# A change to a kernel

A Trainium2 kernel in raw Bass. Each change is traced through the code before it is run; then its result is given, and at the end why.

## The inputs

From the reference program:

~~~python
D_MODEL = 1024
BATCH = 1
SEQ = 1024
DEPTH = 1
DEC_BATCH = 1
DEC_SEQ = 256
PAST_LEN = 128
N_ATT_HEADS = 4
ATT_HEAD_DIM = 64
ATT_V_DIM = 2 * ATT_HEAD_DIM
ROT_DIM = ATT_HEAD_DIM // 4
ROPE_THETA = 500000.0
Q_BLOCK = 128
ATT_QK_W = N_ATT_HEADS * 2 * ATT_HEAD_DIM
ATT_V_W = N_ATT_HEADS * ATT_V_DIM
HY_WIDTH = 512
FILTER_EMB = 33
FILTER_HIDDEN = 64
DECAY_TARGET = 1e-2
FAST_DECAY_PCT = 0.3
SLOW_DECAY_PCT = 1.5
N_BRANCH = 2
IN_W = 2 * ATT_QK_W + ATT_V_W + 3 * HY_WIDTH + N_BRANCH * D_MODEL
N_MEM = 256
X_HEADS = 4
X_HEAD_DIM = D_MODEL // X_HEADS
N_EXPERTS = 16
EC_CAPACITY_FACTOR = 2
EXPERT_FF = 1024
EPS = 1e-6
kernel_name = "hybrid_diffattn_hyena_ec_encoder"
F32 = jnp.float32
~~~

The reference program's inputs, by name, type and shape:

~~~text
x_prompt: float32 [1, 1024, 1024]
x_sample: float32 [1, 256, 1024]
mem_prompt: float32 [1, 256, 1024]
mem_sample: float32 [1, 256, 1024]
norm_mix: float32 [1, 1024]
w_in: float32 [1, 1024, 5120]
lambda_q1: float32 [1, 64]
lambda_k1: float32 [1, 64]
lambda_q2: float32 [1, 64]
lambda_k2: float32 [1, 64]
subln: float32 [1, 128]
w_br_attn: float32 [1, 512, 1024]
hy_conv_w: float32 [1, 3, 1536]
hy_conv_b: float32 [1, 1536]
filt_w1: float32 [1, 33, 64]
filt_b1: float32 [1, 64]
filt_w2: float32 [1, 64, 64]
filt_b2: float32 [1, 64]
filt_w3: float32 [1, 64, 1024]
filt_freq: float32 [1, 64]
filt_bias: float32 [1, 512]
w_br_hyena: float32 [1, 512, 1024]
w_out: float32 [1, 1024, 1024]
norm_x: float32 [1, 1024]
norm_mem: float32 [1, 1024]
w_xq: float32 [1, 1024, 1024]
w_xkv: float32 [1, 1024, 2048]
w_xo: float32 [1, 1024, 1024]
norm_ffn: float32 [1, 1024]
w_router: float32 [1, 1024, 16]
w_exp_gate: float32 [1, 16, 1024, 1024]
w_exp_up: float32 [1, 16, 1024, 1024]
w_exp_down: float32 [1, 16, 1024, 1024]
norm_final: float32 [1024]
~~~

## The kernel

This version passes the check below. Parts that the changes do not touch are left out, as marked.

~~~python
from contextlib import ExitStack
import numpy as np
import concourse.bass as bass
from concourse import mybir
F32 = mybir.dt.float32
U32 = mybir.dt.uint32
BF16 = mybir.dt.bfloat16
ACT = mybir.ActivationFunctionType
ALU = mybir.AluOpType
AX = mybir.AxisListType
P = 128
D = 1024
KD = D // P
LP, LS = 1024, 256
T = LP + LS
NTP, NTS = LP // P, LS // P
NT = NTP + NTS
CHUNKS = [(0, 512), (512, 512), (1024, 256)]
HEADS, DH, DV = 4, 64, 128
ROT = DH // 4
HY = 512
HG = HY // P
EMB, FH = 33, 64
COL_K, COL_V, COL_HY = 512, 1024, 1536
# ... lines 25 to 27 left out
NE, FF = 16, 1024
CP, CS = 2 * LP // NE, 2 * LS // NE
CE = CP + CS
EPS = 1e-6
LAM_INIT = 0.2
PI_LOW = 3.1415925
INV_2PI = float(np.float32(1 / (2 * np.pi)))
TWO_PI_A = 6.28125
TWO_PI_B = float(2 * np.pi - 6.28125)
ROUND = 12582912.0
V_MIX, V_X, V_MEM, V_FFN = 0, 8, 16, 24
V_CW, V_CB, V_FB, V_SUB, V_FREQ, V_B1, V_B2 = 32, 68, 80, 84, 85, 86, 87
NV = 88
def shape_tables():
# ... lines 42 to 74 left out
    perm = np.zeros((P, P), f)
# ... lines 76 to 88 left out
class Count:
    def __init__(self, eng, sem):
        self.eng, self.sem, self.base, self.n = eng, sem, 0, 0
    def inc(self, ins):
        ins.then_inc(self.sem, 1)
        self.n += 1
    def value(self):
        return self.base + self.n
    def wait(self):
        self.eng.wait_ge(self.sem, self.base + self.n)
    def enter(self, i, per):
        self.start, self.per = self.base + self.n, per
        self.base, self.n = i * per + (self.start - per), 0
    def leave(self, passes):
# ... lines 103 to 110 stand in the diff
s_mm  smax_ready exp_ready  w_ready w_tr wt_ready pv_mm o_ready
 sub_sum sub_root sub_ready sub_tr at_ready
mg_in_0 mg_in_1 mg_mm mg_sig  m_ready wo_in xr_in wo_mm x1_ready
mem_in_0 mem_in_1 wxv_in_0 wxv_in_1 vm_mm vm_ready xb_in_0 xb_in_1 xb_mm q_ready xk_ready
xs_mm  xmax_ready xexp_ready  xp_ready xp_tr pt_ready xo_mm ot_ready
wx_in_0 wx_in_1 xo2_mm x2_ready acc_out acc_out_s hn_out_0 hn_out_1 wr_in rt_mm  rt_low rt_exp aff_ready aff_tr
# ... lines 117 to 119 left out
def encoder_kernel(nc, a, out_p, out_s):
    def rows_of(p, s, t, n):
        return (p if t < n else s)[(t % n) * P:(t % n + 1) * P, :]
    x_rows = [rows_of(a["x_prompt"][0], a["x_sample"][0], t, NTP) for t in range(NT)]
    out_rows = [rows_of(out_p[0], out_s[0], t, NTP) for t in range(NT)]
    mem_rows = [rows_of(a["mem_prompt"][0], a["mem_sample"][0], t, 2) for t in range(4)]
    w_in = a["w_in"][0]
# ... lines 127 to 129 left out
    with ExitStack() as ctx:
        sem = {n: ctx.enter_context(nc.semaphore(n)) for n in SEMS}
        arena = ctx.enter_context(nc.sbuf_tensor("arena", [P, 204 * 256], F32))
        PS = ctx.enter_context(nc.psum_tensor("banks", [P, 8, 512], F32))
        def at(kb, *dims):
            n = int(np.prod(dims))
            v = arena[:, int(kb * 256):int(kb * 256) + n]
            if len(dims) == 2:
                v = v.rearrange("p (a b) -> p a b", a=dims[0])
            if len(dims) == 3:
                v = v.rearrange("p (a b c) -> p a b c", a=dims[0], b=dims[1])
            return v
        def small(name, shape, dt=F32):
            return ctx.enter_context(nc.sbuf_tensor(name, shape, dt))
        vec, ident, perm = small("vec", [P, NV]), small("ident_sb", [P, P]), small("perm_sb", [P, P])
        ones, eps = small("ones", [P, 2]), small("eps", [P, 1])
        stat = small("stat", [P, 3, 16])
        invn = small("invn", [P, 2, HG])
        att = small("att", [P, 2, 4, 4])
        lam = small("lam", [P, 4])
        sub = small("sub", [P, 3, NT * HEADS])
        rw = small("rw", [P, KD, NE])
        idx_p, idx_s, idx_q = small("idx_p", [P, NE], U32), small("idx_s", [CS, NE], U32), small("idx_q", [P, NE], U32)
        gates = small("gates", [P, 2, NE])
        now_p, now_s = small("now_p", [P, 1], U32), small("now_s", [CS, 1], U32)
# ... lines 155 to 178 stand in the diff
        WT = [at(144 + 4 * i, KD, P) for i in range(2)]
        WQ, WK = at(160, KD, P), at(164, KD, P)
        QKRAW, RT = [at(168, T), at(173, T)], at(178, T)
        QK = [[at(100 + 5 * i, T) for i in range(3)], [at(184 + 5 * i, T) for i in range(3)]]
        LAMV = at(152, 4, DH)
        SQ = at(120, NT, HY)
        MT = at(60, KD, T)
        MGW = [(at(152 + 12 * b, KD, P), at(156 + 12 * b, KD, P), at(160 + 12 * b, HG, P), at(162 + 12 * b, HG, P))
# ... lines 187 to 213 left out
        FIN = [at(4 * t, D) for t in range(NT)]
        def blocked(dram, c0, n):
            return dram[:, bass.ds(c0, n)].rearrange("(k p) c -> p k c", p=P)
        def bank4(b):
            return PS[:, b, :].rearrange("p (a c) -> p a c", a=4)
        def wide(v, n):
            return v.unsqueeze(2).to_broadcast([v.shape[0], v.shape[1], n])
# ... lines 221 to 226 stand in the diff
            return (4 * q if q < 5 else 20 + 20 * (q - 5)) + 4
        DFT_ALL = 20 + 5 * 20
        N_MEM, N_X, N_FFN = NT, NT + 4, 2 * NT + 4
        NORMED = N_FFN + NT
        tiles = [slice(t * P, (t + 1) * P) for t in range(NT)]
        def keys(i):
            return (0, LP) if i < NTP else (LP, LS)
# ... lines 234 to 253 left out
        def roped(h, j):
            done = [part for job in TURN_JOBS[:j] for part, _ in job]
            return 3 * h + done.count(0), 6 * h + 2 * done.count(1)
# ... lines 257 to 264 stand in the diff
                sp.dma_start(VROW[row:row + r, :], v[0].rearrange("(r c) -> r c", c=P)).then_inc(sem["vec_in"], 16)
# ... lines 266 to 293 stand in the diff
            for g in range(HG):
                if g == 2:
                    sp.dma_start(WV, blocked(w_in, COL_V, HY)).then_inc(sem["wv_in"], 16)
                    sp.dma_start(COS, a["rope_cos"]).then_inc(sem["rope_in"], 16)
                    sp.dma_start(SIN, a["rope_sin"]).then_inc(sem["rope_in"], 16)
                if g >= 2:
                    sp.wait_ge(sem["hy_mm"], 3 * (2 * HG + g - 1))
                sp.dma_start(HYW[3 + g % 2], blocked(w_in, COL_HY + P * g, P)).then_inc(sem[f"hy_in_{g % 2}"], 16)
            sp.wait_ge(sem["inv_mm"], 3 * HG)
            for h in range(HEADS):
                if h:
                    sp.wait_ge(sem["qk_mm"], 5 * h)
                sp.dma_start(WQ, blocked(w_in, h * P, P)).then_inc(sem["wq_in"], 16)
                sp.dma_start(WK, blocked(w_in, COL_K + h * P, P)).then_inc(sem["wk_in"], 16)
            def merge_load(B, b):
                ga, gb, wa, wh = MGW[b]
                s = sem[f"mg_in_{b}"]
                sp.dma_start(ga, blocked(w_in, B * P + COL_GA, P)).then_inc(s, 16)
                sp.dma_start(gb, blocked(w_in, B * P + COL_GB, P)).then_inc(s, 16)
                sp.dma_start(wa, blocked(a["w_br_attn"][0], B * P, P)).then_inc(s, 16)
                sp.dma_start(wh, blocked(a["w_br_hyena"][0], B * P, P)).then_inc(s, 16)
# ... lines 315 to 319 left out
            sp.dma_start(perm[:, :], a["reverse"]).then_inc(sem["rev_in"], 16)
            sp.wait_ge(sem["s_mm"], 2 * UNITS)
            sp.dma_start(WO[1], blocked(a["w_out"][0], 512, 512)).then_inc(sem["wo_in"], 16)
            sp.wait_ge(sem["sub_ready"], 1)
            sp.dma_start(WO[0], blocked(a["w_out"][0], 0, 512)).then_inc(sem["wo_in"], 16)
# ... lines 325 to 331 left out
            sp.dma_start(X[:, 0:NTP, :], a["x_prompt"][0].rearrange("(t p) d -> p t d", p=P)).then_inc(sem["xr_in"], 16)
            sp.dma_start(X[:, NTP:NT, :], a["x_sample"][0].rearrange("(t p) d -> p t d", p=P)).then_inc(sem["xr_in"], 16)
            for m in (2, 3):
                sp.wait_ge(sem["xn_ready"], N_MEM + m - 1)
                sp.dma_start(MS[m % 2], mem_rows[m]).then_inc(sem[f"mem_in_{m % 2}"], 16)
            def xq_load(B, b):
                sp.dma_start(XQW[b], blocked(a["w_xq"][0], B * P, P)).then_inc(sem[f"xb_in_{b}"], 16)
                sp.dma_start(XKW[b], blocked(a["w_xkv"][0], B * P, P)).then_inc(sem[f"xb_in_{b}"], 16)
# ... lines 340 to 342 left out
            sp.dma_start(WXV[0], blocked(a["w_xkv"][0], D, 512)).then_inc(sem["wxv_in_0"], 16)
# ... lines 344 to 348 left out
            sp.dma_start(WXV[1], blocked(a["w_xkv"][0], D + 512, 512)).then_inc(sem["wxv_in_1"], 16)
            sp.wait_ge(sem["vm_mm"], 8)
            sp.dma_start(WXO[0], blocked(a["w_xo"][0], 0, 512)).then_inc(sem["wx_in_0"], 16)
            sp.wait_ge(sem["xs_mm"], NT)
            sp.dma_start(WXO[1], blocked(a["w_xo"][0], 512, 512)).then_inc(sem["wx_in_1"], 16)
            def expert_halves(e, first, which):
# ... lines 355 to 357 left out
                for n in which:
                    s, dst, w, c0 = halves[n]
# ... lines 360 to 369 left out
                sp.wait_ge(sem["xn_ready"], N_FFN + t + 1)
# ... lines 371 to 393 left out
        def _(pool):
            taps = Count(pool, sem["h_pool"])
            for r in range(NT):
                pool.wait_ge(sem["h_dve"], taps_at(r)[1])
                taps.inc(pool.tensor_tensor(SF[:, r, :], TAP[:, r % 2, 0, :], TAP[:, r % 2, 1, :], ALU.add))
                taps.inc(pool.tensor_tensor(DF[:, r, :], TAP[:, r % 2, 0, :], TAP[:, r % 2, 1, :], ALU.subtract))
            pool.wait_ge(sem["dft_mm"], 40)
# ... lines 401 to 419 left out
            def scatter(e, first):
# ... lines 421 to 428 left out
                pool.indirect_dma_start(acc, bass.IndirectOffsetOnAxis(ap=out_p_idx[:, 0:1], axis=0), YP, None,
                                        compute_op=ALU.add).then_inc(sem["scatter_p"], 16)
                pool.indirect_dma_start(acc_quarters, bass.IndirectOffsetOnAxis(ap=out_q_idx[:, 0:1], axis=0), YS, None,
                                        compute_op=ALU.add).then_inc(sem["scatter_s"], 16)
# ... lines 433 to 445 left out
        def _(pe):
            def product(out, pairs):
                for n, (l, r) in enumerate(pairs):
                    last = pe.matmul(out, l, r, start=(n == 0), stop=(n == len(pairs) - 1))
                return last
# ... lines 451 to 477 stand in the diff
                if q >= 2:
                    wait("dft_dve", dft_read(q - 2))
                for kind in (0, 2, 1, 3):
                    src = (even, odd)[kind % 2][kind // 2]
                    if j < 4:
                        pairs = [(FWD[:, kind, m, tiles[j]], src[:, 4 * (kind % 2) + m, :]) for m in range(4)]
# ... lines 484 to 533 stand in the diff
            loads = [3, 3]
            for g in range(HG):
# ... lines 536 to 542 stand in the diff
                else:
                    wait("inv_used", g)
                for odd in range(2):
                    product(PS[:, 3 + odd, :], [(KS[:, j, 2 * odd + s, tiles[g]], INV[:, 2 * odd + s, j, :])
                                                for s in range(2) for j in range(4)]).then_inc(sem["inv_mm"], 1)
                for odd in range(2):
                    last = product(PS[:, 5, odd * P:(odd + 1) * P],
                                   [(KS[:, 4, 2 * odd + s, tiles[g]], INVS[:, 2 * odd + s, :]) for s in range(2)])
                last.then_inc(sem["inv_mm"], 1)
            def project_job(h, j):
                if j == 0:
                    wait("wq_in", 16 * (h + 1))
                    wait("wk_in", 16 * (h + 1))
                    if h == 0:
                        wait("raw_ready", 3 * HG)
                        wait("inv_used", HG)
# ... lines 559 to 564 left out
                for n, (part, chunk) in enumerate(RAW_JOBS[j]):
                    c0, cn = CHUNKS[chunk]
                    last = product(PS[:, job_bank(h, j), n * cn:(n + 1) * cn],
                                   [((WQ, WK)[part][:, k, :], UT[:, k, c0:c0 + cn]) for k in range(KD)])
                last.then_inc(sem["qk_mm"], 1)
            def turn_job(h, j):
                wait("raw_qk", 5 * (h + 1))
                if h and j:
                    wait("q_roped", roped(h, j)[0])
                    wait("k_roped", roped(h, j)[1])
                for n, (part, chunk) in enumerate(TURN_JOBS[j]):
                    c0, cn = CHUNKS[chunk]
                    last = product(PS[:, job_bank(h, j), n * cn:(n + 1) * cn], [(perm[:, :], QKRAW[part][:, c0:c0 + cn])])
# ... lines 578 to 602 left out
            def values(u):
# ... lines 604 to 609 left out
                product(PS[:, 6, (u % 4) * P:(u % 4 + 1) * P],
                        [(WT[u % 2][:, m, :], V[:, k0 // P + m, tiles[h]]) for m in range(kn // P)]).then_inc(sem["pv_mm"], 1)
# ... lines 612 to 614 left out
            for t in range(NT):
                if t >= 2:
                    wait("v_ready", t - 1)
                product(PS[:, 6 + t % 2, :], [(UT[:, k, tiles[t]], WV[:, k, :]) for k in range(KD)]).then_inc(sem["v_mm"], 1)
# ... lines 619 to 795 left out
            wait("rev_in", 16)
            wait("sorted_ready", 1)
            product(PS[:, 2, 0:4 * NE], [(perm[:, :], SORTED.rearrange("p k h -> p (k h)"))]).then_inc(sem["reversed"], 1)
# ... lines 799 to 801 left out
            pe.transpose(PS[:, 4, 2 * NE:3 * NE], SLOT_V[:, CS:CS + P], ident[0:NE, 0:NE]).then_inc(sem["idx_tr"], 1)
# ... lines 803 to 828 left out
            def down(e, first, last_one):
# ... lines 830 to 832 left out
                for n in range(2):
                    wait(f"ed{n}", e * 16 + 16)
                    product(PS[:, 6 + n, :], [(HE[:, f, 0:CP], WD[n][:, f, :]) for f in range(FF // P)]).then_inc(sem["dn_mm"], 1)
# ... lines 836 to 851 left out
                down(e, False, False)
            gate_up(NE - 1, False)
# ... lines 854 to 875 stand in the diff
                if q:
                    steps.wait()
# ... lines 878 to 903 stand in the diff
            act.wait_ge(sem["pad_zero"], 11)
# ... lines 905 to 911 stand in the diff
                act.wait_ge(sem["qk_mm"], 5 * h + j + 1)
                if h and j == 0:
                    act.wait_ge(sem["q_roped"], 3 * h)
                    act.wait_ge(sem["k_roped"], 6 * h)
                for n, (part, chunk) in enumerate(RAW_JOBS[j]):
                    c0, cn = CHUNKS[chunk]
                    last = act.copy(QKRAW[part][:, c0:c0 + cn], PS[:, job_bank(h, j), n * cn:(n + 1) * cn])
# ... lines 919 to 928 left out
            def maps(u):
                before, groups = turned(u)
                for g in range(groups):
# ... lines 932 to 935 left out
                    act.copy(WT[u % 2][:, 4 * g:4 * g + m, :], bank4(4 + g)[:, 0:m, :]).then_inc(sem["wt_ready"], 1)
            for j in range(5):
                raw_out_job(0, j)
            for t in range(NT):
                act.wait_ge(sem["v_mm"], t + 1)
                act.copy(V[:, t, :], PS[:, 6 + t % 2, :]).then_inc(sem["v_ready"], 1)
# ... lines 942 to 949 left out
            act.activation(sub[:, 1, :], sub[:, 0, :], ACT.Sqrt, scale=1.0 / DV, bias=eps[:, 0:1]).then_inc(sem["sub_root"], 1)
            def gates_out(B, b, first):
                for n, (c0, cn) in enumerate(CHUNKS):
# ... lines 953 to 956 left out
                    for part in range(2):
                        act.activation(SG[:, s, part, 0:cn], PS[:, 4 * s + part, 0:cn], ACT.Sigmoid).then_inc(sem["mg_sig"], 1)
# ... lines 959 to 969 left out
            def queries_out(B, b):
                for n, (c0, cn) in enumerate(CHUNKS):
                    act.wait_ge(sem["xb_mm"], B * 4 + (n + 1))
                    act.copy(QX[:, bass.ds(B, 1), c0:c0 + cn].rearrange("p a n -> p (a n)"), PS[:, 4 * b + n, 0:cn]).then_inc(sem["q_ready"], 1)
# ... lines 974 to 987 left out
            for i in range(NT):
                if i + 1 < NT:
                    cross_exps(i + 1)
                for half in range(2):
                    act.wait_ge(sem["xp_tr"], 2 * i + half + 1)
                    if i >= 2:
                        act.wait_ge(sem["xo_mm"], 2 * (i - 1))
                    act.copy(PT[i % 2][:, 4 * half:4 * half + 4, :], bank4(4 + half)).then_inc(sem["pt_ready"], 1)
# ... lines 996 to 1012 left out
            fin = Count(act, sem["fin_act"])
            for t in range(NT):
# ... lines 1015 to 1018 left out
                fin.wait()
                fin.inc(act.activation(stat[:, 1, t:t + 1], stat[:, 0, t:t + 1], ACT.Sqrt, scale=1.0 / D, bias=eps[:, 0:1]))
# ... lines 1021 to 1095 stand in the diff
                dve.reciprocal(stat[:, 2, col], stat[:, 1, col]).then_inc(sem["root_rec"], 1)
                if q >= 2:
                    dve.wait_ge(sem["xn_tr"], 2 * (q - 1))
                if stored and q >= N_FFN + 2:
                    dve.wait_ge(sem[f"hn_out_{q % 2}"], 16 * ((q - N_FFN) // 2))
                dve.wait_ge(sem["root_rec"], q + 1)
                dve.tensor_scalar(XN[q % 2], src, stat[:, 2, col], None, ALU.mult).then_inc(sem["xn_ready"], 1)
            def rows_in(q, dst, t, gain):
                for half in range(2):
                    dve.wait_ge(sem["xn_tr"], 2 * q + half + 1)
                    g = vec[:, gain + 4 * half:gain + 4 * half + 4]
                    dve.tensor_tensor(dst[:, 4 * half:4 * half + 4, tiles[t]], bank4(6 + half), wide(g, P), ALU.mult).then_inc(sem["ut_ready"], 1)
            def norm_stage(q0, n, src, dst, gain, stored=False):
                scaled(q0, src(0), stored)
                for t in range(n):
# ... lines 1111 to 1118 stand in the diff
                col = [V_CW + 12 * k + channel_tile for k in range(3)]
                segs = ((1, 0, LP), (LP + 3, LP, LS))
                for off, o, n in segs:
                    conv.inc(dve.tensor_scalar(to[:, o:o + n], raw[:, off:off + n], vec[:, col[1]:col[1] + 1],
                                               vec[:, V_CB + channel_tile:V_CB + channel_tile + 1], ALU.mult, ALU.add))
                for k, shift in ((0, -1), (2, 1)):
                    for m, (off, o, n) in enumerate(segs):
                        conv.wait()
                        ins = dve.scalar_tensor_tensor(to[:, o:o + n], raw[:, off + shift:off + shift + n], vec[:, col[k]:col[k] + 1],
# ... lines 1128 to 1134 stand in the diff
                else:
# ... lines 1136 to 1143 stand in the diff
                for out, l, r, op in ((T0, A0, P0, ALU.mult), (T1, B0, Q0, ALU.mult), (T0, T0, T1, ALU.subtract),
                                      (T1, A0, Q0, ALU.mult), (A0, B0, P0, ALU.mult), (T1, T1, A0, ALU.add),
                                      (A0, A1, P1, ALU.mult), (B0, B1, Q1, ALU.mult), (A0, A0, B0, ALU.subtract),
                                      (B0, A1, Q1, ALU.mult), (A1, B1, P1, ALU.mult), (B0, B0, A1, ALU.add),
                                      (P0, T0, A0, ALU.add), (P1, T1, B0, ALU.subtract),
                                      (Q0, T0, A0, ALU.subtract), (Q1, T1, B0, ALU.add)):
                    spec.wait()
                    spec.inc(dve.tensor_tensor(out, l, r, op))
                spec.wait()
            for c0, c1 in ((0, 1), (LP + 1, LP + 3), (LP + LS + 3, LP + LS + 4)):
                dve.memset(RAW0[:, c0:c1], 0.0).then_inc(sem["pad_zero"], 1)
            dve.memset(stat[:, :, :], 0.0).then_inc(sem["pad_zero"], 1)
            hz = step
            for g in range(HG):
# ... lines 1158 to 1161 left out
                for odd in range(2):
                    for s, bank, c0, c1, o, n in ((0, 3 + odd, 0, 512, 0, LP), (1, 5, odd * P, (odd + 1) * P, LP, LS)):
                        dst = Z[:, g, o + odd:o + n:2]
                        ins = dve.scalar_tensor_tensor(dst, PS[:, bank, c0:c1], invn[:, s, g:g + 1], dst, ALU.mult, ALU.add)
                        if odd and s:
                            ins.then_inc(sem["inv_used"], 1)
# ... lines 1168 to 1177 left out
            dve.tensor_reduce(lam[:, 0:1], LAMV[:, 0, :], AX.X, ALU.add).then_inc(sem["lam_sum"], 1)
            dve.tensor_reduce(lam[:, 1:2], LAMV[:, 2, :], AX.X, ALU.add).then_inc(sem["lam_sum"], 1)
# ... lines 1180 to 1182 left out
            dve.tensor_scalar(lam[:, 0:1], lam[:, 0:1], -LAM_INIT, None, ALU.add).then_inc(sem["lam_ready"], 1)
            dve.wait_ge(sem["inv_mm"], 3 * HG)
# ... lines 1185 to 1190 left out
            def rotate(h, j):
                q, k0, k1 = QK[h % 2]
                dve.wait_ge(sem["pm_mm"], 5 * h + j + 1)
                for n, (part, chunk) in enumerate(TURN_JOBS[j]):
# ... lines 1195 to 1198 left out
                    c0, cn = CHUNKS[chunk]
                    cols, o = slice(c0, c0 + cn), c0 % LP
                    raw = QKRAW[part][:, cols]
# ... lines 1202 to 1257 left out
            for q in range(3 * HEADS):
                h, n = q // 3, q % 3
                c0, cn = CHUNKS[n]
# ... lines 1261 to 1460 left out
~~~

## The check

Each version is built for the chip and then run in the instruction-level simulator with its race detector on. The run must end, and the outputs must be finite and agree with the reference within bounds. A version can fail by a data race, a semaphore race, a deadlock, NaN or inf, wrong values, a read of memory that it has not written, or a refusal by the build. The simulator fills memory that was never written with NaN and refuses most reads of bytes that still belong to an earlier tile. The race detector takes semaphore waits and drains, with what follows from them, as order. Queue order serves between TensorE's matmuls and transposes, except in the row-tile case below; on another engine it does not order a compute instruction's write after an earlier compute instruction's read, whatever the distance. It also counts as data races, when nothing orders them, two engines on one PSUM bank and 32-partition quadrant, reads included; two matmuls from different row tiles of one tiling mode into one bank and quadrant; and two Pool instructions in which different Q7 cores both read or both write the same 16 partitions, the cores being counted from each operand's start partition. A wait on an engine's compute instruction covers its earlier compute instructions. Most reads of SBUF or PSUM bytes last written under another tensor's name are refused, padding included.

## Change 1, to the kernel above

~~~diff
--- before.py
+++ after.py
@@ -103,8 +103,8 @@
         assert self.n == self.per, (self.n, self.per)
         self.base, self.n = 0, self.start + passes * self.per
 SEMS = """dve_step vec_zero vec_in vec_tr vec_ready const_in rev_in feat_in decay_in fwd_in inv_in
-mlp_mm  arg_ready sin_ready h_mm h_dve tap_abs sums_ready h_pool norm_mm invn_ready
-dft_mm dft_act dft_dve x_in_0 x_in_1 x_in_2 norm_act root_rec xn_ready xn_tr ut_ready
+mlp_mm mlp_used arg_ready sin_ready h_mm h_dve tap_abs taps_sum sums_ready h_pool norm_mm invn_ready
+dft_mm dft_act dft_dve x_in_0 x_in_1 x_in_2 x_in_3 x_in_4 norm_act root_rec xn_ready xn_tr ut_ready
 hy_in_0 hy_in_1 hy_in_2 hy_mm raw_ready pad_zero  conv_done z_ready z_tr zt_ready
 inv_mm  inv_used hz_ready wv_in v_mm v_ready lam_in  lam_sum lam_exp lam_ready
 wq_in wk_in rope_in qk_mm raw_qk pm_mm  q_roped k_roped k_zero
@@ -155,24 +155,23 @@
         turn = small("turn", [P, 1])
         out_p_idx, out_q_idx = small("out_p_idx", [P, 1], U32), small("out_q_idx", [P, 1], U32)
         UT = at(0, KD, T)
-        SF, DF = at(0, NT, HY), at(20, NT, HY)
-        DEC = at(60, NT, HY)
-        KS = at(80, 5, 4, HY)
-        TAP = at(80, 2, 2, HY)
-        FWD, FWDS = at(120, 4, 4, 512), at(152, 4, P)
-        FEAT, W3F, H1, H2 = at(154, T), at(159, 2 * HY), at(163, T), at(168, T)
-        ARG, RND, W1F, W2F, VROW = at(173, T), at(178, T), at(183, P), at(183.5, P), at(184, P)
-        HACC, HAB = at(186, 2, HY), at(192, 4, HY).rearrange("p (r s) c -> p r s c", r=2)
-        XS = [at(182 + 4 * i, D) for i in range(3)]
+        XS = at(80, NT, D)
         XN = [at(194 + 4 * i, D) for i in range(2)]
         SQJ = at(202, D // 2).bitcast(BF16)
+        FEAT, H1, ARG, RND, H2 = at(60, T), at(65, T), at(70, T), at(75, T), at(140, T)
+        W3F, W1F, W2F, VROW = at(145, 2 * HY), at(149, P), at(149.5, P), at(150, P)
+        SF, DF = at(80, NT, HY), at(100, NT, HY)
+        DEC = at(120, NT, HY)
+        TAP, HAB, HACC = at(188, 2, 2, HY), at(196, 2, HY), at(200, 2, HY)
         Z = at(40, HG, T)
         ZT = at(60, NT, HY)
+        HYW = [at(154 + 4 * i, KD, P) for i in range(3)] + [at(60, KD, P), at(64, KD, P)]
         RAW, CX, CH = [at(166, LP + LS + 4), at(171.25, LP + LS + 4)], at(176.5, T), at(182, T)
         RAW0, CX0 = at(68, LP + LS + 4), at(73.25, T)
-        HYW = [at(154 + 4 * i, KD, P) for i in range(3)] + [at(60, KD, P), at(64, KD, P)]
-        TEF, TE, AB, TT = at(60, 2, HY), at(188, 2, HY), at(192, 4, HY), at(200, 2, HY)
-        INV, INVS = at(154, 4, 4, 512), at(186, 4, P)
+        FWD, FWDS = at(120, 4, 4, 512), at(152, 4, P)
+        KS = at(154, 5, 4, HY)
+        TEF, TE, AB, T0, T1 = at(194, 2, HY), at(80, 2, HY), at(194, 4, HY), at(84, HY), at(202, HY)
+        INV, INVS = at(86, 4, 4, 512), at(118, 4, P)
         V, AO, AT = at(80, NT, HY), at(60, NT, HY), at(100, HEADS, T)
         WV, COS, SIN = at(120, KD, HY), at(136, LP), at(140, LP)
         PP = [[at(120 + 8 * i + 4 * c, LP) for c in range(2)] for i in range(2)]
@@ -221,6 +220,12 @@
         def taps_at(r):
             before = 2 * r + (r > 0) + (r > NTP)
             return before + 2, before + 2 + (r in (0, NTP))
+        BESIDE = {(1, 0): [("layer", 0), ("layer", 1)], (1, 1): [("layer", 2)], (3, 0): [("turn", 0)],
+                  (3, 1): [("taps", 0)], (3, 2): [("taps", 1)],
+                  (4, 0): [("taps", 2)], (4, 1): [("taps", 3)], (4, 2): [("taps", 4)],
+                  (5, 0): [("taps", 5)], (5, 1): [("taps", 6)], (5, 2): [("turn", 1)],
+                  (6, 0): [("taps", 7)], (6, 1): [("taps", 8)], (6, 2): [("taps", 9)],
+                  (7, 1): [("norms", 0)], (7, 2): [("turn", 2)]}
         def taps_summed(r):
             return 2 * (r + 1) - 1 - (r >= NTP)
         def dft_read(q):
@@ -257,8 +262,14 @@
         block = ctx.enter_context(nc.Block())
         @block.sync
         def _(sp):
+            sp.dma_start(ident[:, :], a["ident"]).then_inc(sem["const_in"], 16)
+            def x_load(i):
+                x = a["x_prompt"] if 2 * i < NTP else a["x_sample"]
+                r = 2 * i * P - (0 if 2 * i < NTP else LP)
+                sp.dma_start(XS[:, 2 * i:2 * i + 2, :], x[0][r:r + 2 * P, :].rearrange("(t p) d -> p t d", p=P)
+                             ).then_inc(sem[f"x_in_{i}"], 16)
+            x_load(0)
             sp.wait_ge(sem["vec_zero"], 1)
-            n_vec = 0
             for row, v, r in ((V_MIX, a["norm_mix"], 8), (V_X, a["norm_x"], 8), (V_MEM, a["norm_mem"], 8),
                               (V_FFN, a["norm_ffn"], 8), (V_CB, a["hy_conv_b"], 12), (V_FB, a["filt_bias"], 4),
                               (V_SUB, a["subln"], 1)):
@@ -266,28 +277,29 @@
             sp.dma_start(VROW[V_CW:V_CW + 36, :], a["hy_conv_w"][0].rearrange("k (r c) -> (k r) c", c=P)).then_inc(sem["vec_in"], 16)
             for row, v in ((V_FREQ, a["filt_freq"]), (V_B1, a["filt_b1"]), (V_B2, a["filt_b2"])):
                 sp.dma_start(VROW[row:row + 1, 0:FH], v).then_inc(sem["vec_in"], 16)
-            sp.dma_start(ident[:, :], a["ident"]).then_inc(sem["const_in"], 16)
-            sp.dma_start(perm[:, :], a["perm"]).then_inc(sem["const_in"], 16)
+            for i in range(1, NT // 2):
+                x_load(i)
+            def hyena_load(b):
+                c0 = COL_HY + HY * (1 + b % 2) + P * (b // 2)
+                sp.dma_start(HYW[b % 3], blocked(w_in, c0, P)).then_inc(sem[f"hy_in_{b % 3}"], 16)
+            hyena_load(0)
             sp.dma_start(FEAT[0:EMB, :], a["feat"]).then_inc(sem["feat_in"], 16)
             sp.dma_start(W1F[0:EMB, 0:FH], a["filt_w1"][0]).then_inc(sem["feat_in"], 16)
             sp.dma_start(W2F[0:FH, 0:FH], a["filt_w2"][0]).then_inc(sem["feat_in"], 16)
             sp.dma_start(W3F[0:FH, :], a["filt_w3"][0]).then_inc(sem["feat_in"], 16)
+            hyena_load(1)
+            hyena_load(2)
             sp.dma_start(DEC, a["decay"]).then_inc(sem["decay_in"], 16)
+            sp.dma_start(perm[:, :], a["perm"]).then_inc(sem["const_in"], 16)
+            sp.dma_start(rw[:, :, :], blocked(a["w_router"][0], 0, NE)).then_inc(sem["wr_in"], 16)
+            for b in range(3, 2 * HG):
+                sp.wait_ge(sem["hy_mm"], 3 * (b - 2))
+                hyena_load(b)
+            sp.wait_ge(sem["h_mm"], NT)
+            sp.wait_ge(sem["h_dve"], taps_at(NT - 1)[1])
             sp.dma_start(FWD, a["fwd_p"]).then_inc(sem["fwd_in"], 16)
             sp.dma_start(FWDS, a["fwd_s"].rearrange("p a b c -> p (a b) c")).then_inc(sem["fwd_in"], 16)
-            sp.dma_start(rw[:, :, :], blocked(a["w_router"][0], 0, NE)).then_inc(sem["wr_in"], 16)
-            sp.wait_ge(sem["norm_mm"], 1)
-            for t in range(NT):
-                if t >= 3:
-                    sp.wait_ge(sem["xn_ready"], t - 2)
-                sp.dma_start(XS[t % 3], x_rows[t]).then_inc(sem[f"x_in_{t % 3}"], 16)
-            sp.wait_ge(sem["h_mm"], NT)
-            for b in range(2 * HG):
-                if b >= 3:
-                    sp.wait_ge(sem["hy_mm"], 3 * (b - 2))
-                c0 = COL_HY + HY * (1 + b % 2) + P * (b // 2)
-                sp.dma_start(HYW[b % 3], blocked(w_in, c0, P)).then_inc(sem[f"hy_in_{b % 3}"], 16)
-            sp.wait_ge(sem["z_ready"], HG)
+            sp.wait_ge(sem["dft_mm"], 20)
             sp.dma_start(INV, a["inv_p"]).then_inc(sem["inv_in"], 16)
             sp.dma_start(INVS, a["inv_s"].rearrange("p a b c -> p (a b) c")).then_inc(sem["inv_in"], 16)
             sp.wait_ge(sem["dft_mm"], 40)
@@ -451,27 +463,39 @@
             def wait(name, v):
                 pe.wait_ge(sem[name], v)
             wait("vec_in", 16 * 11)
-            wait("const_in", 32)
+            wait("const_in", 16)
             pe.transpose(PS[:, 0, 0:NV], VROW[0:NV, :], ident[0:NV, 0:NV]).then_inc(sem["vec_tr"], 1)
-            wait("feat_in", 64)
-            wait("vec_ready", 1)
-            for layer, (w, h) in enumerate(((W1F, FEAT), (W2F, H1))):
-                if layer:
-                    wait("sin_ready", 1)
-                for n, (c0, cn) in enumerate(CHUNKS):
-                    product(PS[:, n, 0:cn], [(w, h[:, c0:c0 + cn])]).then_inc(sem["mlp_mm"], 1)
-            wait("sin_ready", 2)
-            for r in range(NT):
-                if r >= 4:
-                    wait("h_dve", taps_at(r - 4)[0])
-                b = 2 * (r % 4)
-                product(PS[:, b, :], [(H2[:, tiles[r]], W3F[:, 0:HY])])
-                product(PS[:, b + 1, :], [(H2[:, tiles[r]], W3F[:, HY:2 * HY])]).then_inc(sem["h_mm"], 1)
-            wait("sums_ready", 1)
-            for s in range(2):
-                for g in range(HG):
-                    last = product(PS[:, 0, 4 * s + g:4 * s + g + 1], [(HACC[:, s, tiles[g]], ones[:, 0:1])])
-            last.then_inc(sem["norm_mm"], 1)
+            def turn_rows(q):
+                wait("xn_ready", q + 1)
+                for half in range(2):
+                    if q >= 1:
+                        wait("ut_ready", 2 * (q - 1) + half + 1)
+                    for k in range(4):
+                        last = pe.transpose(PS[:, 6 + half, k * P:(k + 1) * P], XN[q % 2][:, tiles[4 * half + k]], ident[:, :])
+                    last.then_inc(sem["xn_tr"], 1)
+            for t in range(NT):
+                turn_rows(t)
+            def filter_layer(layer, n):
+                c0, cn = CHUNKS[n]
+                w, h = ((W1F, FEAT), (W2F, H1))[layer]
+                if n == 2:
+                    wait("mlp_used", 3 * layer + 1)
+                product(PS[:, 6 + n % 2, 0:cn], [(w, h[:, c0:c0 + cn])]).then_inc(sem["mlp_mm"], 1)
+            def filter_taps(r):
+                if r == 0:
+                    wait("sin_ready", 2)
+                if r in (0, 7):
+                    wait("zt_ready", 3 if r == 0 else 6)
+                else:
+                    wait("h_dve", taps_at(r - 1)[0])
+                product(PS[:, 6, :], [(H2[:, tiles[r]], W3F[:, 0:HY])])
+                product(PS[:, 7, :], [(H2[:, tiles[r]], W3F[:, HY:2 * HY])]).then_inc(sem["h_mm"], 1)
+            def filter_norms():
+                wait("sums_ready", 1)
+                for s in range(2):
+                    for g in range(HG):
+                        last = product(PS[:, 6, 4 * s + g:4 * s + g + 1], [(HACC[:, s, tiles[g]], ones[:, 0:1])])
+                last.then_inc(sem["norm_mm"], 1)
             def dft(q, even, odd):
                 j = q % 5
                 b = 4 * (q % 2)
@@ -484,50 +508,53 @@
                     else:
                         pairs = [(FWDS[:, kind, :], src[:, NTP + kind % 2, :])]
                     product(PS[:, b + kind, :], pairs).then_inc(sem["dft_mm"], 1)
-            wait("h_pool", 2 * NT)
-            wait("fwd_in", 32)
-            wait("invn_ready", 1)
-            for q in range(5):
-                dft(q, (SF, DF), (SF, DF))
-            def turn_rows(q):
-                wait("xn_ready", q + 1)
-                for half in range(2):
-                    if q >= 1:
-                        wait("ut_ready", 2 * (q - 1) + half + 1)
-                    for k in range(4):
-                        last = pe.transpose(PS[:, 6 + half, k * P:(k + 1) * P], XN[q % 2][:, tiles[4 * half + k]], ident[:, :])
-                    last.then_inc(sem["xn_tr"], 1)
-            wait("dft_dve", dft_read(3))
-            for t in range(NT):
-                turn_rows(t)
-            def hyena_project(b, slot, arrived, first_bank):
-                wait(f"hy_in_{arrived[0]}", arrived[1])
-                for n, (c0, cn) in enumerate(CHUNKS):
-                    product(PS[:, first_bank + n, 0:cn], [(HYW[slot][:, k, :], UT[:, k, c0:c0 + cn]) for k in range(KD)]
-                            ).then_inc(sem["hy_mm"], 1)
+            def hyena_chunk(b, n, slot, first_bank):
+                c0, cn = CHUNKS[n]
+                product(PS[:, first_bank + n, 0:cn], [(HYW[slot][:, k, :], UT[:, k, c0:c0 + cn]) for k in range(KD)]
+                        ).then_inc(sem["hy_mm"], 1)
             def turn_z(g):
                 wait("z_ready", g + 1)
                 for part, (n0, n1) in enumerate(((0, 4), (4, 8), (8, 10))):
                     if part == 2:
                         wait("zt_ready", 3 * g + 1)
-                    elif g >= 1:
-                        wait("zt_ready", 3 * g if part == 0 else 3 * g - 1)
                     for r in range(n0, n1):
                         base, odd = (256 * (r % 4), r // 4) if r < NTP else (LP, r - NTP)
                         last = pe.transpose(PS[:, 6 + part % 2, (r - n0) * P:(r - n0 + 1) * P],
                                             Z[:, g, base + odd:base + 256:2], ident[:, :])
                     last.then_inc(sem["z_tr"], 1)
-            wait("dft_dve", dft_read(4))
+            wait("feat_in", 64)
             wait("ut_ready", 2 * NT)
+            for n in range(3):
+                filter_layer(0, n)
             for b in range(2 * HG):
+                wait(f"hy_in_{b % 3}", 16 * (b // 3 + 1))
                 if b >= 2:
                     wait("raw_ready", b - 1)
-                hyena_project(b, b % 3, (b % 3, 16 * (b // 3 + 1)), 3 * (b % 2))
-                if b >= 2 and b % 2 == 0:
-                    turn_z(b // 2 - 1)
+                for n in range(3):
+                    hyena_chunk(b, n, b % 3, 3 * (b % 2))
+                    for kind, r in BESIDE.get((b, n), []):
+                        if kind == "layer":
+                            wait("sin_ready", 1)
+                            filter_layer(1, r)
+                        elif kind == "taps":
+                            filter_taps(r)
+                        elif kind == "norms":
+                            filter_norms()
+                        else:
+                            if r == 1:
+                                wait("h_dve", taps_at(6)[0])
+                            if r == 2:
+                                wait("invn_ready", 1)
+                            turn_z(r)
+            wait("h_pool", 2 * NT)
+            wait("fwd_in", 32)
+            wait("raw_ready", 2 * HG)
+            wait("zt_ready", 9)
+            for q in range(5):
+                dft(q, (SF, DF), (SF, DF))
+            wait("dft_dve", dft_read(3))
             turn_z(HG - 1)
             wait("zt_ready", 3 * HG)
-            wait("raw_ready", 2 * HG)
             for q in range(5, 10):
                 dft(q, (ZT, ZT), (ZT, ZT))
             wait("dft_dve", dft_read(8))
@@ -536,7 +563,9 @@
                 loads[g % 2] += 1
                 if g >= 1:
                     wait("raw_ready", 2 * HG + g)
-                hyena_project(2 * HG + g, 3 + g % 2, (g % 2, 16 * loads[g % 2]), 0)
+                wait(f"hy_in_{g % 2}", 16 * loads[g % 2])
+                for n in range(3):
+                    hyena_chunk(2 * HG + g, n, 3 + g % 2, 0)
                 if g == 0:
                     wait("dft_dve", DFT_ALL)
                     wait("inv_in", 32)
@@ -854,22 +883,6 @@
             down(NE - 1, False, True)
         @block.scalar
         def _(act):
-            for layer, h in enumerate((H1, H2)):
-                act.wait_ge(sem["arg_ready"], layer + 1)
-                act.activation(h, ARG, ACT.Sin).then_inc(sem["sin_ready"], 1)
-            for r in range(NT):
-                act.wait_ge(sem["h_dve"], taps_at(r)[1])
-                if r >= 2:
-                    act.wait_ge(sem["dve_step"], 14 + taps_summed(r - 2))
-                act.activation(HAB[:, r % 2, :, :], TAP[:, r % 2, :, :], ACT.Abs).then_inc(sem["tap_abs"], 1)
-            def spectra(q):
-                for n, kind in enumerate((0, 2)):
-                    act.wait_ge(sem["dft_mm"], 4 * q + n + 1)
-                    if q >= 1:
-                        act.wait_ge(sem["dft_dve"], dft_read(q - 1))
-                    act.copy((TEF if q < 5 else TE)[:, n, :], PS[:, 4 * (q % 2) + kind, :]).then_inc(sem["dft_act"], 1)
-            for q in range(5):
-                spectra(q)
             steps = Count(act, sem["norm_act"])
             def normed(q, src):
                 col = q % 16
@@ -878,26 +891,50 @@
                 steps.inc(act.activation(SQJ, src, ACT.Square, accum_out=stat[:, 0, col:col + 1]))
                 steps.wait()
                 steps.inc(act.activation(stat[:, 1, col:col + 1], stat[:, 0, col:col + 1], ACT.Sqrt, scale=1.0 / D, bias=eps[:, 0:1]))
-            act.wait_ge(sem["pad_zero"], 7)
+            act.wait_ge(sem["vec_zero"], 1)
             for t in range(NT):
-                act.wait_ge(sem[f"x_in_{t % 3}"], 16 * (t // 3 + 1))
-                normed(t, XS[t % 3])
-            def raw_out(b, raw, first_bank):
-                for n, off in enumerate((1, 513, LP + 3)):
-                    cn = CHUNKS[n][1]
-                    act.wait_ge(sem["hy_mm"], 3 * b + n + 1)
-                    last = act.copy(raw[:, off:off + cn], PS[:, first_bank + n, 0:cn])
-                last.then_inc(sem["raw_ready"], 1)
+                act.wait_ge(sem[f"x_in_{t // 2}"], 16)
+                normed(t, XS[:, t, :])
+            def sines(layer):
+                act.wait_ge(sem["arg_ready"], layer + 1)
+                act.activation((H1, H2)[layer], ARG, ACT.Sin).then_inc(sem["sin_ready"], 1)
+            def magnitudes(r):
+                act.wait_ge(sem["h_dve"], taps_at(r)[1])
+                if r >= 1:
+                    act.wait_ge(sem["taps_sum"], taps_summed(r - 1))
+                act.activation(HAB, TAP[:, r % 2, :, :], ACT.Abs).then_inc(sem["tap_abs"], 1)
+            def spectra(q):
+                for n, kind in enumerate((0, 2)):
+                    act.wait_ge(sem["dft_mm"], 4 * q + n + 1)
+                    if q >= 1:
+                        act.wait_ge(sem["dft_dve"], dft_read(q - 1))
+                    act.copy((TEF if q < 5 else TE)[:, n, :], PS[:, 4 * (q % 2) + kind, :]).then_inc(sem["dft_act"], 1)
+            def raw_chunk(b, n, raw, first_bank):
+                off, cn = (1, 513, LP + 3)[n], CHUNKS[n][1]
+                act.wait_ge(sem["hy_mm"], 3 * b + n + 1)
+                ins = act.copy(raw[:, off:off + cn], PS[:, first_bank + n, 0:cn])
+                if n == 2:
+                    ins.then_inc(sem["raw_ready"], 1)
             def z_out(g):
                 for part, (n0, n1) in enumerate(((0, 4), (4, 8), (8, 10))):
                     act.wait_ge(sem["z_tr"], 3 * g + part + 1)
                     act.copy(ZT[:, n0:n1, tiles[g]], bank4(6 + part % 2)[:, 0:n1 - n0, :]).then_inc(sem["zt_ready"], 1)
+            sines(0)
+            act.wait_ge(sem["pad_zero"], 7)
             for b in range(2 * HG):
                 if b >= 2:
                     act.wait_ge(sem["conv_done"], b - 1)
-                raw_out(b, RAW[b % 2], 3 * (b % 2))
-                if b >= 2 and b % 2 == 0:
-                    z_out(b // 2 - 1)
+                for n in range(3):
+                    raw_chunk(b, n, RAW[b % 2], 3 * (b % 2))
+                    for kind, r in BESIDE.get((b, n), []):
+                        if kind == "taps":
+                            magnitudes(r)
+                        elif kind == "turn":
+                            z_out(r)
+                        elif (kind, r) == ("layer", 2):
+                            sines(1)
+            for q in range(5):
+                spectra(q)
             z_out(HG - 1)
             for q in range(5, 10):
                 spectra(q)
@@ -905,7 +942,8 @@
             for g in range(HG):
                 if g >= 1:
                     act.wait_ge(sem["conv_done"], 2 * HG + g)
-                raw_out(2 * HG + g, RAW0, 0)
+                for n in range(3):
+                    raw_chunk(2 * HG + g, n, RAW0, 0)
             act.wait_ge(sem["lam_sum"], 2)
             act.activation(lam[:, 2:4], lam[:, 0:2], ACT.Exp).then_inc(sem["lam_exp"], 1)
             def raw_out_job(h, j):
@@ -1021,75 +1059,18 @@
         @block.vector
         def _(dve):
             dve.memset(VROW, 0.0)
-            dve.memset(at(154, 30 * 256), 0.0)
-            dve.memset(ones[:, :], 1.0)
-            dve.memset(eps[:, :], EPS).then_inc(sem["vec_zero"], 1)
-            dve.wait_ge(sem["vec_tr"], 1)
-            dve.tensor_copy(vec[:, :], PS[:, 0, 0:NV]).then_inc(sem["vec_ready"], 1)
-            dve.wait_ge(sem["vec_ready"], 1)
-            c = step = Count(dve, sem["dve_step"])
-            for layer, vb in enumerate((V_B1, V_B2)):
-                if layer:
-                    dve.wait_ge(sem["sin_ready"], 1)
-                for n, (c0, cn) in enumerate(CHUNKS):
-                    dve.wait_ge(sem["mlp_mm"], 3 * layer + n + 1)
-                    c.inc(dve.tensor_scalar(ARG[:, c0:c0 + cn], PS[:, n, 0:cn], vec[:, vb:vb + 1], vec[:, V_FREQ:V_FREQ + 1],
-                                            ALU.add, ALU.mult))
-                c.wait()
-                c.inc(dve.tensor_scalar(RND, ARG, INV_2PI, ROUND, ALU.mult, ALU.add))
-                c.wait()
-                c.inc(dve.tensor_scalar(RND, RND, ROUND, None, ALU.subtract))
-                for part in (TWO_PI_A, TWO_PI_B):
-                    c.wait()
-                    c.inc(dve.scalar_tensor_tensor(ARG, RND, -part, ARG, ALU.mult, ALU.add))
-                c.wait()
-                dve.tensor_scalar(ARG, ARG, PI_LOW, -PI_LOW, ALU.min, ALU.max).then_inc(sem["arg_ready"], 1)
-            c = Count(dve, sem["h_dve"])
-            dve.wait_ge(sem["decay_in"], 16)
-            for r in range(NT):
-                dve.wait_ge(sem["h_mm"], r + 1)
-                if r >= 2:
-                    dve.wait_ge(sem["h_pool"], 2 * (r - 1))
-                c.wait() if r else None
-                for side in range(2):
-                    c.inc(dve.tensor_tensor(TAP[:, r % 2, side, :], PS[:, 2 * (r % 4) + side, :], DEC[:, r, :], ALU.mult))
-                assert c.value() == taps_at(r)[0]
-                c.wait()
-                if r in (0, NTP):
-                    c.inc(dve.memset(TAP[0:1, r % 2, 1, :], 0.0))
-                    c.wait()
-                assert c.value() == taps_at(r)[1]
-                into = HACC[:, r // NTP, :]
-                dve.wait_ge(sem["tap_abs"], r + 1)
-                if r in (0, NTP):
-                    step.inc(dve.tensor_tensor(into, HAB[:, r % 2, 0, :], HAB[:, r % 2, 1, :], ALU.add))
-                else:
-                    for side in range(2):
-                        step.wait()
-                        step.inc(dve.tensor_tensor(into, HAB[:, r % 2, side, :], into, ALU.add))
-            step.wait()
-            dve.memset(lam[:, :], 0.0).then_inc(sem["sums_ready"], 1)
-            dve.wait_ge(sem["norm_mm"], 1)
-            dve.reciprocal(invn[:, :, :].rearrange("p a b -> p (a b)"), PS[:, 0, 0:2 * HG]).then_inc(sem["invn_ready"], 1)
+            dve.memset(eps[:, :], EPS)
+            dve.memset(FEAT, 0.0)
+            dve.memset(at(145, 5 * 256), 0.0)
+            dve.memset(ones[:, :], 1.0).then_inc(sem["vec_zero"], 1)
             for raw in RAW:
                 for c0, c1 in ((0, 1), (LP + 1, LP + 3), (LP + LS + 3, LP + LS + 4)):
                     dve.memset(raw[:, c0:c1], 0.0).then_inc(sem["pad_zero"], 1)
             dve.memset(att[:, :, :, :], 0.0).then_inc(sem["pad_zero"], 1)
-            spec = Count(dve, sem["dft_dve"])
-            def butterflies(q, to):
-                b = 4 * (q % 2)
-                dve.wait_ge(sem["dft_act"], 2 * q + 2)
-                dve.wait_ge(sem["dft_mm"], 4 * q + 4)
-                te = TEF if q < 5 else TE
-                spec.inc(dve.tensor_tensor(to[0], te[:, 0, :], PS[:, b + 1, :], ALU.add))
-                spec.inc(dve.tensor_tensor(to[1], te[:, 0, :], PS[:, b + 1, :], ALU.subtract))
-                spec.inc(dve.tensor_tensor(to[2], PS[:, b + 3, :], te[:, 1, :], ALU.add))
-                spec.inc(dve.tensor_tensor(to[3], PS[:, b + 3, :], te[:, 1, :], ALU.subtract))
-                assert spec.value() == dft_read(q)
-            for q in range(5):
-                if q:
-                    spec.wait()
-                butterflies(q, [KS[:, q, m, :] for m in range(4)])
+            dve.wait_ge(sem["vec_tr"], 1)
+            dve.tensor_copy(vec[:, :], PS[:, 0, 0:NV]).then_inc(sem["vec_ready"], 1)
+            dve.wait_ge(sem["vec_ready"], 1)
+            step = Count(dve, sem["dve_step"])
             def scaled(q, src, stored):
                 dve.wait_ge(sem["norm_act"], 2 * q + 2)
                 col = slice(q % 16, q % 16 + 1)
@@ -1111,8 +1092,50 @@
                     if t + 1 < n:
                         scaled(q0 + t + 1, src(t + 1), stored)
                     rows_in(q0 + t, dst, t, gain)
-            dve.wait_ge(sem["dft_mm"], 20)
-            norm_stage(0, NT, lambda t: XS[t % 3], UT, V_MIX)
+            norm_stage(0, NT, lambda t: XS[:, t, :], UT, V_MIX)
+            def angles(layer):
+                c, vb = step, (V_B1, V_B2)[layer]
+                if layer:
+                    dve.wait_ge(sem["sin_ready"], 1)
+                for n, (c0, cn) in enumerate(CHUNKS):
+                    dve.wait_ge(sem["mlp_mm"], 3 * layer + n + 1)
+                    dve.tensor_scalar(ARG[:, c0:c0 + cn], PS[:, 6 + n % 2, 0:cn], vec[:, vb:vb + 1], vec[:, V_FREQ:V_FREQ + 1],
+                                      ALU.add, ALU.mult).then_inc(sem["mlp_used"], 1)
+                dve.wait_ge(sem["mlp_used"], 3 * layer + 3)
+                c.inc(dve.tensor_scalar(RND, ARG, INV_2PI, ROUND, ALU.mult, ALU.add))
+                c.wait()
+                c.inc(dve.tensor_scalar(RND, RND, ROUND, None, ALU.subtract))
+                for part in (TWO_PI_A, TWO_PI_B):
+                    c.wait()
+                    c.inc(dve.scalar_tensor_tensor(ARG, RND, -part, ARG, ALU.mult, ALU.add))
+                c.wait()
+                dve.tensor_scalar(ARG, ARG, PI_LOW, -PI_LOW, ALU.min, ALU.max).then_inc(sem["arg_ready"], 1)
+            taps, sums = Count(dve, sem["h_dve"]), Count(dve, sem["taps_sum"])
+            def decayed(r):
+                if r == 0:
+                    dve.wait_ge(sem["decay_in"], 16)
+                else:
+                    taps.wait()
+                dve.wait_ge(sem["h_mm"], r + 1)
+                if r >= 2:
+                    dve.wait_ge(sem["h_pool"], 2 * (r - 1))
+                for side in range(2):
+                    taps.inc(dve.tensor_tensor(TAP[:, r % 2, side, :], PS[:, 6 + side, :], DEC[:, r, :], ALU.mult))
+                assert taps.value() == taps_at(r)[0]
+                taps.wait()
+                if r in (0, NTP):
+                    taps.inc(dve.memset(TAP[0:1, r % 2, 1, :], 0.0))
+                    taps.wait()
+                assert taps.value() == taps_at(r)[1]
+                into = HACC[:, r // NTP, :]
+                dve.wait_ge(sem["tap_abs"], r + 1)
+                if r in (0, NTP):
+                    sums.inc(dve.tensor_tensor(into, HAB[:, 0, :], HAB[:, 1, :], ALU.add))
+                else:
+                    for side in range(2):
+                        sums.wait()
+                        sums.inc(dve.tensor_tensor(into, HAB[:, side, :], into, ALU.add))
+                assert sums.value() == taps_summed(r)
             conv, done = step, Count(dve, sem["conv_done"])
             def short_conv(b, raw, to, channel_tile):
                 dve.wait_ge(sem["raw_ready"], b + 1)
@@ -1128,7 +1151,7 @@
                                                        to[:, o:o + n], ALU.mult, ALU.add)
                         (done if k == 2 and m == 1 else conv).inc(ins)
                 done.wait()
-            for b in range(2 * HG):
+            def hyena_input(b):
                 g = b // 2
                 if b % 2 == 0:
                     short_conv(b, RAW[0], CX, HG + g)
@@ -1136,8 +1159,37 @@
                     short_conv(b, RAW[1], CH, 2 * HG + g)
                     dve.tensor_tensor(Z[:, g, :], CX, CH, ALU.mult).then_inc(sem["z_ready"], 1)
                     dve.wait_ge(sem["z_ready"], g + 1)
+            angles(0)
+            hyena_input(0)
+            angles(1)
+            hyena_input(1)
+            hyena_input(2)
+            for b, tiles_before in ((3, (0, 1)), (4, (2, 3, 4)), (5, (5, 6)), (6, (7, 8))):
+                for r in tiles_before:
+                    decayed(r)
+                hyena_input(b)
+            decayed(9)
+            sums.wait()
+            dve.memset(lam[:, :], 0.0).then_inc(sem["sums_ready"], 1)
+            dve.wait_ge(sem["norm_mm"], 1)
+            dve.reciprocal(invn[:, :, :].rearrange("p a b -> p (a b)"), PS[:, 6, 0:2 * HG]).then_inc(sem["invn_ready"], 1)
+            hyena_input(7)
+            spec = Count(dve, sem["dft_dve"])
+            def butterflies(q, to):
+                b = 4 * (q % 2)
+                dve.wait_ge(sem["dft_act"], 2 * q + 2)
+                dve.wait_ge(sem["dft_mm"], 4 * q + 4)
+                te = TEF if q < 5 else TE
+                spec.inc(dve.tensor_tensor(to[0], te[:, 0, :], PS[:, b + 1, :], ALU.add))
+                spec.inc(dve.tensor_tensor(to[1], te[:, 0, :], PS[:, b + 1, :], ALU.subtract))
+                spec.inc(dve.tensor_tensor(to[2], PS[:, b + 3, :], te[:, 1, :], ALU.add))
+                spec.inc(dve.tensor_tensor(to[3], PS[:, b + 3, :], te[:, 1, :], ALU.subtract))
+                assert spec.value() == dft_read(q)
+            for q in range(5):
+                if q:
+                    spec.wait()
+                butterflies(q, [KS[:, q, m, :] for m in range(4)])
             A0, A1, B0, B1 = (AB[:, m, :] for m in range(4))
-            T0, T1 = TT[:, 0, :], TT[:, 1, :]
             for q in range(5, 10):
                 butterflies(q, [A0, A1, B0, B1])
                 P0, P1, Q0, Q1 = (KS[:, q - 5, m, :] for m in range(4))
~~~

### Trace

1. The diff, in order.
 - SEMS adds mlp_used, taps_sum, x_in_3 and x_in_4.
 - The arena is remapped: XS 80–120 KB, SF/DF 80–120, DEC 120–140, TAP 188–196, HAB 196–200, HACC 200–204, KS 154–194, INV 86–118, ZT 60–80 over FEAT/H1/ARG/RND.
 - BESIDE places filter work between projections.
 - SP: ident and x loads go first; perm and rw go later; FWD and INV get new gates.
 - PE: `const_in` falls from 32 to 16; the filter uses banks 6 and 7.
 - ACT and DVE follow the new order; PS[:, 6] feeds invn.

2. Space and initial bytes. XS is 10·4 KB = 40 KB, ending at 120. KS is 40 KB, ending at 194. T1 ends at 204, the arena size. `at(145, 5 * 256)` zeroes 145–150, which is W3F, W1F and W2F; VROW (150–150.5) and FEAT have their own memsets. All precede the ones memset that increments vec_zero, and SP waits for vec_zero before loading them. The zero padding is preserved.

3. x loads. i=4 gives r = 8·128−1024 = 0 of x_sample, rows 0–255. Each load has its own semaphore x_in_i, waited at 16, so five in-flight loads cannot satisfy each other's waits.

4. Can z_out(0) overwrite ARG (70–75) while ACT's Sin still reads it? Part 1 writes rows 4–7, at 68–76 KB. sines(1) is issued at BESIDE (1,1), before raw_chunk(1,2), whose copy gives raw_ready 2. PE at b=3 executes `wait("raw_ready", b - 1)` = 2 before turn_z(0), so z_tr carries Sin's completion. H1 and FEAT reads are PE's own, before z_tr. RND is covered by z_ready from DVE.

5. PSUM banks 6 and 7. filter_layer(0,2) takes bank 6 after mlp_used 1; layer 1 follows sin_ready 1, hence all of angles(0); layer (1,2) waits for mlp_used 4. turn 0 needs z_ready 1, which follows angles(1). taps 0 and 7 wait for zt_ready 3 and 6; other taps wait for h_dve of r−1. turn 1 waits for taps_at(6)[0], and turn 2 for invn_ready. Before dft, raw_ready 8 and zt_ready 9 free every bank. turn_z(3) follows dft_read(3), the last reader of banks 4–7. Each handover has its wait.

6. Circular waits? At b=1, ACT's sines(1) needs angles(1), after hyena_input(0), which needs only raw_ready 1. At b=3, PE needs raw_ready 2; taps 0 needs z_out(0); DVE runs decayed(0) and (1) after hyena_input(2), whose raw_ready 3 is earlier. At b=6, ACT needs conv_done 5, from hyena_input(4) after taps 2–4. Tap 9 at (6,2) follows raw_chunk(6,2), so hyena_input(6) can run before decayed(9). At b=7, norms need decayed(9), and hyena_input(7) comes after invn. pad_zero reaches 6+1 = 7, later 11. No cycle.

7. Tap buffers. decayed(2) rewrites TAP[0] after h_pool 2, both Pool reads of r=0, and tap_abs was already waited on. HAB is single: magnitudes(r) waits for taps_sum of r−1. taps_at(0) = (2,3) and taps_at(1) = (5,5), matching the increments. Pool's SF/DF writes over XS follow DVE's h_dve, and DVE had consumed norm_act and XS.

8. Later overlays. FWD replaces DEC, H2, W3F and VROW after h_mm 10 and the last h_dve. KS writes follow dft_mm, itself after h_pool 20 and raw_ready 8. AB over TEF: ACT's spectra(5) waited for dft_read(4) and DVE waits for dft_act 12, so q=4's TEF reads are finished. INV follows dft_mm 20. HYW counts: hy_in_0 gets loads 0, 3 and 6, so loads=[3,3] then waits for 64, consistent.

9. const_in. SP issues `sp.dma_start(ident[:, :], a["ident"]).then_inc(sem["const_in"], 16)` first, and later `sp.dma_start(perm[:, :], a["perm"]).then_inc(sem["const_in"], 16)`. Between them SP waits only for vec_zero. The old PE wait took both increments, 32. The new line is `wait("const_in", 16)`. Can perm's increments help meet it? The Trainium skill's DMA page says that a DMA's engines post their +1s independently, that completion is not FIFO per issuing engine, and that two DMAs in flight on one semaphore can fill each other's count. So 16 may consist partly of perm's increments while ident is still landing.

10. Does another wait fix it? PE's preceding `wait("vec_in", 16 * 11)` covers other DMAs. SP's issue of perm depends on no PE progress and no const_in value: the hyena loads before perm are b=0..2, and the first hy_mm wait comes after perm. Nothing printed orders perm's increment after PE's wait. Feat, decay and x loads lie between in issue, but issue order is not completion order. The suspicion stands.

11. A consequence: perm is read in turn_job (`perm[:, :]`), formerly covered by the wait for 32. No printed line now waits for const_in 32. Lines 559–564 and 578–602 are not visible, and no added line supplies it. That read is met much later than step 9.

12. Weighing. The remapping, banks and interleaving close. The fault met first is the wait for 16 on a semaphore that two unordered in-flight DMAs increment; it is independent of timing for a detector that works from order. The perm read ranks after it. The remaining doubt is whether the detector treats DMAs of one issuing queue as finishing in order, in which case both would be accepted. The forecast is a semaphore race on const_in.

Verdict before the run: it fails with a semaphore race (chance of passing: 32 in 100).

### Result

The version failed with a semaphore race.

~~~text
SemaphoreRace: SP (I-78) increments semaphore 105:const_in from 16 to 32 and is not ordered after PE (I-506)'s wait for it >= 16, which can be met by SP (I-52) (incremented it to 16) and also by this update: on hardware the wait may pass after either.
~~~

## Trying a fix

Step 9 found this fault. SP (I-52) is the `ident` load and SP (I-78) the `perm` load, both on `const_in`; PE (I-506) is `wait("const_in", 16)`. Ordering `perm` after that wait through `vec_tr` cures it, and a wait for 32 is put ahead of step 11's `perm` read.

~~~diff
--- before.py
+++ after.py
@@ -291,4 +291,5 @@
             hyena_load(2)
             sp.dma_start(DEC, a["decay"]).then_inc(sem["decay_in"], 16)
+            sp.wait_ge(sem["vec_tr"], 1)
             sp.dma_start(perm[:, :], a["perm"]).then_inc(sem["const_in"], 16)
             sp.dma_start(rw[:, :, :], blocked(a["w_router"][0], 0, NE)).then_inc(sem["wr_in"], 16)
@@ -549,4 +550,5 @@
             wait("h_pool", 2 * NT)
             wait("fwd_in", 32)
+            wait("const_in", 32)
             wait("raw_ready", 2 * HG)
             wait("zt_ready", 9)
~~~

PE increments `vec_tr` with the transpose that follows its wait for 16, so the `perm` increment is now ordered after that wait. The wait for 32 before the first `dft` covers every later read of `perm` in `turn_job`. The loads behind `vec_in` and `ident` are issued before SP blocks, so no cycle arises. The total stays 32 for any left-out wait. The main risk is a second fault in the remapped arena or bank handovers, which the first one hid. Chance of passing: 82 in 100.

The patched version passed the check.

The pass confirms that the reported race is gone; the patched version was not run on a chip. The patch cures it: `perm` is issued after PE's wait. It gives up starting `perm`, and `rw` behind it in SP's order, before the `VROW` transpose is done. No run tested the wait for 32 alone. A separate semaphore for `perm` is another place to mend.

## Why change 1 failed

The rule that decides: on a semaphore that several DMAs increment, an increment that a wait did not count is safe only when ordered after that wait, or after the increments that it counted. Issue order from SP gives neither, because DMA completion is not FIFO per issuing engine, as the Trainium skill's DMA page has it. Before change 1 PE waited for the sum of both DMAs, so a pass meant that both had landed.

A chip could be harmed: the page reports stale data seen on trn2 with a shared semaphore. Here PE could transpose with part of `ident` not yet landed and so fill `vec` wrongly, unless the DMAs behind its `vec_in` wait, which SP issues after `ident`, use all of `ident`'s engines. Not run on a chip.

The trace in hindsight. The forecast was right. Steps 9 and 10 decided it. The result settles step 12's doubt for the wait for 16: the detector does not take these two DMAs' increments of `const_in` as ordered by SP's issue order.

Step 11's point, the `perm` read without a wait for 32, admits left-out lines. The patched version does not have it, since PE waits for both DMAs on `const_in` before the first `dft`; whether the failing version would have been reported for it is not run.

To carry over. When a change lowers a wait on a semaphore that several DMAs increment, check that every increment that the new wait does not count is ordered after that wait or after the increments that it counts, or move it to its own semaphore. Then check that each later reader of the split-off data still waits for it.
